# A change to a kernel

A Trainium2 kernel in Tile. Each change is traced through the code before it is run; then its result is given, and at the end why.

## The inputs

From the reference program:

~~~python
D_MODEL = 1024
BATCH = 1
SEQ = 1024
DEPTH = 2
HEAD_DIM = 64
DIFF_HEADS = D_MODEL // (4 * HEAD_DIM)
FOX_HEADS = D_MODEL // (2 * HEAD_DIM)
DIFF_QK = DIFF_HEADS * 2 * HEAD_DIM
DIFF_V = DIFF_HEADS * 2 * HEAD_DIM
FOX_QK = FOX_HEADS * HEAD_DIM
FOX_V = FOX_HEADS * HEAD_DIM
ATTN_IN_SPLIT = (DIFF_QK, DIFF_QK, DIFF_V, FOX_QK, FOX_QK, FOX_V, FOX_HEADS)
ATTN_IN_WIDTH = sum(ATTN_IN_SPLIT)
ATTN_OUT_WIDTH = DIFF_V + FOX_V
Q_BLOCK = 128
FORGET_BIAS_INIT = 3.0
RNN_BLOCK_W = 128
RNN_WIDTH = (4 * D_MODEL // 3) // RNN_BLOCK_W * RNN_BLOCK_W
RNN_BLOCKS = RNN_WIDTH // RNN_BLOCK_W
CONV_WIDTH = 4
RG_C = 8.0
D_FF = 4 * D_MODEL
PLE_DIM = 256
N_ATTN_LAYERS = (DEPTH + 1) // 2
N_REC_LAYERS = DEPTH // 2
NORM_EPS = 1e-6
SUBLN_EPS = 1e-5
kernel_name = "hybrid_diff_fox_rglru_block"
~~~

The reference program's inputs, by name, type and shape:

~~~text
x: float32 [1, 1024, 1024]
p: float32 [2, 1, 1024, 256]
ln_mix_pre: float32 [2, 1024]
ln_mix_post: float32 [2, 1024]
ln_mlp_pre: float32 [2, 1024]
ln_mlp_post: float32 [2, 1024]
mlp_w_up: float32 [2, 1024, 4096]
mlp_w_down: float32 [2, 4096, 1024]
ple_w_proj: float32 [2, 256, 1024]
ple_norm: float32 [2, 1024]
ple_w_gate: float32 [2, 1024, 1024]
attn_w_in: float32 [1, 1024, 3080]
attn_b_forget: float32 [1, 8]
attn_w_out: float32 [1, 1024, 1024]
diff_lambda_q1: float32 [1, 64]
diff_lambda_k1: float32 [1, 64]
diff_lambda_q2: float32 [1, 64]
diff_lambda_k2: float32 [1, 64]
diff_subln: float32 [1, 128]
rec_w_in: float32 [1, 1024, 2560]
rec_conv_w: float32 [1, 4, 1280]
rec_conv_b: float32 [1, 1280]
rec_wx: float32 [1, 10, 128, 128]
rec_bx: float32 [1, 1280]
rec_wa: float32 [1, 10, 128, 128]
rec_ba: float32 [1, 1280]
rec_a_param: float32 [1, 1280]
rec_w_out: float32 [1, 1280, 1024]
~~~

## The kernel

This version passes the check below. Parts that the changes do not touch are left out, as marked.

~~~python
import math
from contextlib import ExitStack
import concourse.bass as bass
import concourse.tile as tile
from concourse import bass_utils, mybir
from concourse.masks import make_identity
from concourse._compat import with_exitstack
F32 = mybir.dt.float32
F32R = mybir.dt.float32r
BF16 = mybir.dt.bfloat16
AF = mybir.ActivationFunctionType
ALU = mybir.AluOpType
PSUM = bass.MemoryType.PSUM
DRAM = bass.MemoryType.DRAM
P = 128
S = 1024
D = 1024
NT = S // P
KB = D // P
HD = 64
DH = 4
FH = 8
PD = 256
FF = 4096
RW = 1280
RB = RW // P
EPS = 1e-6
SUB_EPS = 1e-5
LAM_INIT = 0.8 - 0.6 * math.exp(-0.3 * 0)
NEG = -1.0e30
BIG = 3.0e38
WE = 1056
@with_exitstack
def tile_hybrid_trunk(
    ctx: ExitStack,
    tc: tile.TileContext,
    x, p, ln_mix_pre, ln_mix_post, ln_mlp_pre, ln_mlp_post, mlp_w_up, mlp_w_down,
    ple_w_proj, ple_norm, ple_w_gate, attn_w_in, attn_b_forget, attn_w_out,
    diff_lambda_q1, diff_lambda_k1, diff_lambda_q2, diff_lambda_k2, diff_subln,
    rec_w_in, rec_conv_w, rec_conv_b, rec_wx, rec_bx, rec_wa, rec_ba,
# ... lines 41 to 43 left out
):
    nc = tc.nc
    def f32(ap):
        return ap.bitcast(F32)
    const = ctx.enter_context(tc.tile_pool(name="const", bufs=1))
    dram = ctx.enter_context(tc.tile_pool(name="dram", bufs=1, space=DRAM))
    upool = ctx.enter_context(tc.tile_pool(name="upool", bufs=1))
    wpool = ctx.enter_context(tc.tile_pool(name="wpool", bufs=3))
    rpool = ctx.enter_context(tc.tile_pool(name="rpool", bufs=4))
    ps = ctx.enter_context(tc.tile_pool(name="ps", bufs=2, space=PSUM))
    ident = const.tile([P, P], F32, name="ident")
    make_identity(nc, ident)
    nhalf = const.tile([P, 1], F32, name="nhalf")
    nc.vector.memset(nhalf, -0.5)
    one1 = const.tile([P, 1], F32, name="one1")
    nc.vector.memset(one1, 1.0)
    def row_tile():
        return rpool.tile([P, D], F32, name="row")
    u_h = [upool.tile([P, KB, 512], F32R, name=f"uh{t}") for t in range(2)]
    u_l = [upool.tile([P, KB, 512], F32R, name=f"ul{t}") for t in range(2)]
    hD = [dram.tile([P, D], F32, name=f"hD{t}") for t in range(NT)]
    eD = [[dram.tile([P, D], F32, name=f"eD{l}_{t}") for t in range(NT)] for l in range(2)]
    def bank(tag):
        return ps.tile([P, 512], F32, name=tag, bufs=2 if tag == "tp" else 1)
    turn_ = [0]
    def any_bank():
        turn_[0] += 1
        return bank(("mm", "tp", "av", "tp")[turn_[0] % 4])
    def split(dst_h, dst_l, src):
        nc.scalar.copy(out=dst_h, in_=src)
        nc.vector.tensor_tensor(out=dst_l, in0=src, in1=f32(dst_h), op=ALU.subtract)
# ... lines 75 to 77 left out
    wcount = [0]
    def stage(src, a, n):
        raw = wpool.tile([P, WE], F32, name="wraw", bufs=2)
        pool, tag, nb = wslots[wcount[0] % len(wslots)]
        wcount[0] += 1
        wh = pool.tile([P, WE], F32R, name=tag + "h", bufs=nb)
        wl = pool.tile([P, WE], F32R, name=tag + "l", bufs=nb)
# ... lines 85 to 90 left out
        return w
    def stage_k(wap, k0, nk, c0, ncol):
        src = wap[k0 * P:(k0 + nk) * P, c0:c0 + ncol].rearrange("(k q) c -> q k c", q=P)
        return stage(src, nk, ncol)
    def stage_row(wap, r0):
        return stage_k(wap, r0, 1, 0, D)
    def mm3(dst, lh, ll, rh, rl, start, stop):
        nc.tensor.matmul(dst, lh, rh, start=start, stop=False)
        nc.tensor.matmul(dst, lh, rl, start=False, stop=False)
        nc.tensor.matmul(dst, ll, rh, start=False, stop=stop)
    def feat_group(dst, w, th):
        for kb in range(KB):
            mm3(dst, w.h[:, kb, :], w.l[:, kb, :], u_h[th][:, kb, :], u_l[th][:, kb, :],
                kb == 0, kb == KB - 1)
    def tok_group(dst, tb, pick, kbs=range(KB), lhs=None):
        th, j = divmod(tb, 4)
        sl = slice(j * P, (j + 1) * P)
        for kb in kbs:
            if lhs is None:
                lh, ll = u_h[th][:, kb, sl], u_l[th][:, kb, sl]
            else:
                lh, ll = lhs(kb, th, sl)
            rh, rl = pick(kb)
            mm3(dst, lh, ll, rh, rl, kb == kbs[0], kb == kbs[-1])
    def rms(small, junk, src, n=D, eps=EPS, scale=1.0):
        ss = small.tile([P, 1], F32, name="ss", bufs=4)
        nc.scalar.activation(out=junk, in_=src, func=AF.Square, scale=scale, accum_out=ss)
        ms = small.tile([P, 1], F32, name="ms", bufs=4)
        nc.gpsimd.tensor_scalar(out=ms, in0=ss, scalar1=1.0 / n, scalar2=eps,
                                op0=ALU.mult, op1=ALU.add)
        rs = small.tile([P, 1], F32, name="rs", bufs=4)
        nc.gpsimd.tensor_tensor(out=rs, in0=ms, in1=nhalf, op=ALU.pow)
        return rs
    def scale_gain(dst, src, rs, g):
        nc.vector.scalar_tensor_tensor(out=dst, in0=src, scalar=rs, in1=g,
                                       op0=ALU.mult, op1=ALU.mult)
    def to_u(tb, n):
        th, j = divmod(tb, 4)
        for hf in range(2):
            tp = any_bank()
            for q in range(4):
                kb = hf * 4 + q
                nc.tensor.transpose(tp[:, q * P:(q + 1) * P], n[:, kb * P:(kb + 1) * P], ident)
            dh = u_h[th][:, hf * 4:(hf + 1) * 4, j * P:(j + 1) * P]
            dl = u_l[th][:, hf * 4:(hf + 1) * 4, j * P:(j + 1) * P]
            split(dh, dl, tp.rearrange("p (k t) -> p k t", t=P))
    pend = []
    def to_u_later(tb, n):
        pend.append((tb, n))
    def need_u(tbs):
        todo = [q for q in pend if q[0] in tbs]
        pend[:] = [q for q in pend if q[0] not in tbs]
        for tb, n in todo:
            to_u(tb, n)
    def drain(keep):
        need_u([q[0] for q in pend[:max(0, len(pend) - keep)]])
    def bcast_row(dst, row):
        nc.sync.dma_start(out=dst, in_=row.broadcast_to(list(dst.shape)))
    def log_sigmoid(dst, z, work):
        shp = list(z.shape)
        def t(n):
            return work.tile(shp, F32, name=f"ls_{n}")
        az, e, d, t1, t2, acc = t("az"), t("e"), t("d"), t("t1"), t("t2"), t("acc")
# ... lines 154 to 166 left out
    cols = const.tile([P, 81], F32, name="cols")
    lsp = const.tile([P, RB], F32, name="lsp")
    nlsp = const.tile([P, RB], F32, name="nlsp")
    bfg = const.tile([P, FH], F32, name="bfg")
    neglam = const.tile([P, 1], F32, name="neglam")
    CW, CB, BX, BA, AP_, SUB = 0, 40, 50, 60, 70, 80
    rows = const.tile([81, P], F32, name="rows")
    def load_small():
        nc.sync.dma_start(out=rows[0:40, :], in_=rec_conv_w[0].rearrange("j (n q) -> (j n) q", q=P))
        for off, ap in ((CB, rec_conv_b), (BX, rec_bx), (BA, rec_ba), (AP_, rec_a_param)):
            nc.sync.dma_start(out=rows[off:off + RB, :], in_=ap[0].rearrange("(n q) -> n q", q=P))
        nc.sync.dma_start(out=rows[80:81, :], in_=diff_subln)
        bcast_row(bfg, attn_b_forget)
    def setup_small(work):
        tp = bank("tp")
        nc.tensor.transpose(tp[:, 0:81], rows, ident[0:81, 0:81])
        nc.scalar.copy(out=cols, in_=tp[:, 0:81])
        log_sigmoid(lsp, cols[:, AP_:AP_ + RB], work)
        nc.vector.tensor_scalar(out=lsp, in0=lsp, scalar1=8.0, scalar2=None, op0=ALU.mult)
        nc.vector.tensor_scalar(out=nlsp, in0=lsp, scalar1=-1.0, scalar2=None, op0=ALU.mult)
        nc.vector.tensor_scalar(out=cols[:, SUB:SUB + 1], in0=cols[:, SUB:SUB + 1],
                                scalar1=1.0 - LAM_INIT, scalar2=None, op0=ALU.mult)
        tmp = work.tile([P, 512], F32, name="st", bufs=2)
        lv = tmp[:, 0:4 * HD].rearrange("p (a d) -> p a d", d=HD)
        for i, ap in enumerate((diff_lambda_q1, diff_lambda_k1, diff_lambda_q2, diff_lambda_k2)):
            bcast_row(lv[:, i, :], ap)
        pr = tmp[:, 256:256 + HD]
        ls = tmp[:, 384:386]
        for i in range(2):
            nc.vector.tensor_tensor_reduce(out=pr, in0=lv[:, 2 * i, :], in1=lv[:, 2 * i + 1, :],
                                           scale=1.0, scalar=0.0, op0=ALU.mult, op1=ALU.add,
                                           accum_out=ls[:, i:i + 1])
        nc.scalar.activation(out=ls, in_=ls, func=AF.Exp)
        nc.vector.tensor_tensor(out=neglam, in0=ls[:, 1:2], in1=ls[:, 0:1], op=ALU.subtract)
        nc.vector.tensor_scalar(out=neglam, in0=neglam, scalar1=-LAM_INIT, scalar2=None, op0=ALU.add)
    def ple_setup(layer, work, pt_tag=("pt", 2), ph_tag="pth_", pl_tag="ptl_", hl_bufs=2):
        wt, g_ = [], []
        def one(tb):
            if not wt:
                raw = wpool.tile([P, WE], F32, name="wraw", bufs=2)
                g_.append(raw[:, 0:D])
                bcast_row(g_[0], ple_norm[layer:layer + 1, :])
                wt.extend(stage_row(ple_w_proj[layer], r) for r in range(2))
            pt = work.tile([P, PD], F32, name=pt_tag[0], bufs=pt_tag[1])
            nc.sync.dma_start(out=pt, in_=p[layer, 0, tb * P:(tb + 1) * P, :])
            tp = bank("tp")
            for q in range(2):
                nc.tensor.transpose(tp[:, q * P:(q + 1) * P], pt[:, q * P:(q + 1) * P], ident)
            ph = work.tile([P, PD], F32R, name=ph_tag, bufs=hl_bufs)
            pl = work.tile([P, PD], F32R, name=pl_tag, bufs=hl_bufs)
            split(ph, pl, tp[:, 0:PD])
            acc = ps.tile([P, D], F32, name="sc")
            for nh in range(2):
                cs = slice(nh * 512, (nh + 1) * 512)
                for k in range(2):
                    ks = slice(k * P, (k + 1) * P)
                    mm3(acc[:, cs], ph[:, ks], pl[:, ks], wt[k].h[:, 0, cs], wt[k].l[:, 0, cs],
                        k == 0, k == 1)
            e = row_tile()
            rs = rms(work, e, acc)
            scale_gain(e, acc, rs, g_[0])
            nc.sync.dma_start(out=eD[layer][tb], in_=e)
        return one
    def mixer_attention(woD):
        qD = [dram.tile([P, S], F32, name=f"qD{b}") for b in range(8)]
        kD = [dram.tile([P, S], F32, name=f"kD{b}") for b in range(8)]
        vD = [dram.tile([S, 256], F32, name=f"vD{b}") for b in range(4)]
        oD = [dram.tile([P, S], F32, name=f"oD{b}") for b in range(8)]
        offs = [P * (q * (q + 1)) // 2 for q in range(NT + 1)]
        frD = dram.tile([FH, offs[NT]], F32, name="frD")
        w_in = attn_w_in[0]
        with ExitStack() as cx:
            at = cx.enter_context(tc.tile_pool(name="at", bufs=1))
            zt = at.tile([P, NT, FH], F32, name="zt")
            upfront = [True]
            def feat_tile(c0, dst, scale):
                ws = []
                def group(th):
                    if not ws:
                        ws.append(stage_k(w_in, 0, KB, c0, P))
                    acc = any_bank() if upfront[0] else bank("mm")
                    need_u(range(th * 4, th * 4 + 4))
                    feat_group(acc, ws[0], th)
                    st = at.tile([P, 512], F32, name="st", bufs=2)
                    nc.scalar.mul(out=st, in_=acc, mul=scale)
                    nc.sync.dma_start(out=dst[:, th * 512:(th + 1) * 512], in_=st)
                return [lambda th=th: group(th) for th in range(2)]
            def tok_chunk(c0, dst, extra=0):
                n = 256 + extra
                ws = []
                def group(tb):
                    if not ws:
                        ws.extend(stage_k(w_in, 4 * i, 4, c0, n) for i in range(2))
                    acc = any_bank() if upfront[0] else bank("mm")
                    need_u([tb])
                    tok_group(acc[:, 0:n], tb,
                              lambda kb: (ws[kb // 4].h[:, kb % 4, :], ws[kb // 4].l[:, kb % 4, :]))
                    st = at.tile([P, 512], F32, name="st", bufs=2)
                    nc.scalar.copy(out=st[:, 0:256], in_=acc[:, 0:256])
                    nc.sync.dma_start(out=dst[tb * P:(tb + 1) * P, :], in_=st[:, 0:256])
                    if extra:
                        nc.vector.tensor_tensor(out=zt[:, tb, :], in0=acc[:, 256:n], in1=bfg, op=ALU.add)
                return [lambda tb=tb: group(tb) for tb in range(NT)]
            def load_dup(src, m):
                d = row_tile()
                for hf in range(2):
                    nc.sync.dma_start(out=d[hf * HD:(hf + 1) * HD, :], in_=src[m * HD:(m + 1) * HD, :])
                return d
            def load_map(blk, m):
                kd = load_dup(kD[blk], m)
                kh = at.tile([P, S], F32R, name="kh", bufs=3)
                kl = at.tile([P, S], F32R, name="kl", bufs=3)
                nc.scalar.copy(out=kh, in_=kd)
                nc.gpsimd.tensor_tensor(out=kl, in0=kd, in1=f32(kh), op=ALU.subtract)
                qd = load_dup(qD[blk], m)
                qs = at.tile([P, S], F32R, name="qs", bufs=3)
                nc.scalar.copy(out=qs, in_=qd)
                nc.gpsimd.tensor_tensor(out=qs[HD:P, :], in0=qd[HD:P, :], in1=f32(qs[HD:P, :]),
                                        op=ALU.subtract)
                return kh, kl, qs
            def load_v(c, c0):
                vr = row_tile().rearrange("q (k e) -> q k e", e=P)
                nc.sync.dma_start(out=vr, in_=vD[c].rearrange("(k q) e -> q k e", q=P)[:, :, c0:c0 + P])
                return vr
            def softmax(mp, qb, bias):
                kh, kl, qs = mp
                w = (qb + 1) * P
                sps = ps.tile([P, D], F32, name="sc")
# ... lines 295 to 299 left out
                sn = at.tile([P, S], F32, name="sn", bufs=5)
                nm = at.tile([P, 1], F32, name="nm", bufs=4)
                nc.vector.tensor_tensor_reduce(out=sn[:, :w], in0=sps[:, :w], in1=bias, scale=-1.0,
                                               scalar=BIG, op0=ALU.add, op1=ALU.min, accum_out=nm)
                z = at.tile([P, 1], F32, name="z", bufs=4)
                nc.scalar.activation(out=sn[:, :w], in_=sn[:, :w], func=AF.Exp, scale=-1.0,
                                     bias=nm, accum_out=z)
                r = at.tile([P, 1], F32, name="r", bufs=4)
                nc.vector.reciprocal(out=r, in_=z)
                return sn, r, z
            def attend(g, prob, av, terms):
                def turn(i):
# ... lines 312 to 319 left out
                    th = at.tile([P, 512], F32R, name="pth", bufs=2)
                    tl = at.tile([P, 512], F32R, name="ptl", bufs=2)
                    split(th[:, :n], tl[:, :n], tp[:, :n])
                    return th, tl
                def product(i, pt):
                    for kk in range(2):
                        kb = 2 * i + kk
                        full = not (i == g and kk == 1)
                        rc = slice(kk * 256, kk * 256 + (256 if full else P))
                        oc = slice(0, 256) if full else slice(P, 256)
                        for t, (lh, which) in enumerate(terms):
                            nc.tensor.matmul(av[:, oc], lh[:, kb, :], pt[which][:, rc],
                                             start=(kb == 0 and t == 0),
                                             stop=(kb == 2 * g + 1 and t == len(terms) - 1))
# ... lines 334 to 339 left out
            class Diff:
                def __init__(self, h, direct):
                    self.h, self.direct, self.inv = h, direct, {}
                def load(self):
                    h = self.h
                    self.bias = at.tile([P, S], F32, name="bias", bufs=2)
# ... lines 346 to 355 left out
                    self.vh = at.tile([P, NT, P], F32R, name="vh")
                    self.vl = at.tile([P, NT, P], F32R, name="vl")
                    split(self.vh, self.vl, vr)
                def scores(self, g):
                    prob = []
                    for j in range(2):
# ... lines 362 to 366 left out
                        c1 = at.tile([P, 1], F32, name="c1", bufs=4)
# ... lines 368 to 372 left out
                        r0s = at.tile([P, 1], F32, name="r0s", bufs=8)
# ... lines 374 to 376 left out
                def values(self, g, prob):
# ... lines 378 to 380 left out
                    o = at.tile([P, 256], F32, name="ot", bufs=2)
                    nc.scalar.copy(out=o, in_=av)
                    def norm():
# ... lines 384 to 386 left out
                        oq = at.tile([P, 256], F32, name="oq", bufs=2)
# ... lines 388 to 393 left out
                        def back():
# ... lines 395 to 405 left out
                            else:
                                of = at.tile([P, 256], F32, name="of", bufs=2)
# ... lines 408 to 411 left out
            class Fox:
                def __init__(self, h):
                    self.h = h
                def load(self):
                    pr, s = divmod(self.h, 2)
                    self.pr, self.s = pr, s
                    self.mn, self.lw = ((slice(0, HD), slice(HD, P)) if s == 0 else
                                        (slice(HD, P), slice(0, HD)))
                    self.mp = load_map(4 + pr, s)
                    vr = load_v(2 + pr // 2, (pr % 2) * P)
                    self.vs = at.tile([P, NT, P], F32R, name="vh" if s == 0 else "vl")
                    split(self.vs[:, :, self.mn], self.vs[:, :, self.lw], vr[:, :, s * HD:(s + 1) * HD])
                def scores(self, g):
                    prob = []
                    for j in range(2):
                        qb = 2 * g + j
                        w = (qb + 1) * P
                        b = at.tile([P, S], F32, name="bias", bufs=2)
# ... lines 430 to 439 left out
                def values(self, g, prob):
                    mn, lw = self.mn, self.lw
                    av = bank("av")[:, 0:256]
                    attend(g, prob, av, [(self.vs, 0), (self.vs, 1)])
                    tmp = at.tile([P, 256], F32, name="ot", bufs=2)
                    nc.scalar.copy(out=tmp[mn, :], in_=av[lw, :])
                    o = at.tile([P, 256], F32, name="of", bufs=2)
                    nc.vector.tensor_tensor(out=o[mn, :], in0=av[mn, :], in1=tmp[mn, :], op=ALU.add)
                    nc.sync.dma_start(out=oD[4 + self.pr][mn, g * 256:(g + 1) * 256], in_=o[mn, :])
            def forget_bias():
                lf = at.tile([P, NT, FH], F32, name="lf")
                log_sigmoid(lf, zt, at)
                fr = row_tile()
                tp = ps.tile([P, D], F32, name="sc")
# ... lines 454 to 459 left out
                for qb in range(NT):
                    w = (qb + 1) * P
                    rel = at.tile([P, S], F32, name="sn", bufs=5)
                    nc.vector.tensor_scalar(out=rel[0:FH, :w], in0=cum[0:FH, :w], scalar1=-1.0,
                                            scalar2=cum[0:FH, qb * P:qb * P + 1], op0=ALU.mult, op1=ALU.add)
                    nc.sync.dma_start(out=frD[:, offs[qb]:offs[qb] + w], in_=rel[0:FH, :w])
            def reload(blks):
                for b in blks:
                    t = row_tile()
                    nc.sync.dma_start(out=t, in_=oD[b])
                    for th in range(2):
                        cs = slice(th * 512, (th + 1) * 512)
                        split(u_h[th][:, b, :], u_l[th][:, b, :], t[:, cs])
            def feats(blk):
                c = blk * P if blk < 4 else 1536 + (blk - 4) * P
                return feat_tile(c, qD[blk], HD ** -0.5), feat_tile(c + 512, kD[blk], 1.0)
# ... lines 476 to 479 left out
            def block_work(blk):
                q, k = feats(blk)
                w = q + k
                if blk in vchunk:
                    c0, i, ex = vchunk[blk]
                    w = w + tok_chunk(c0, vD[i], extra=ex)
                return w
            q, k = feats(6)
            c0, i, ex = vchunk[6]
            v = tok_chunk(c0, vD[i], extra=ex)
            for f in v + [forget_bias] + q + k:
                f()
            upfront[0] = False
            ple = ple_setup(0, at, ("st", 2), "pth", "ptl", 2)
            def out_part():
                ws = {}
                def group(nh, tb):
                    if nh not in ws:
                        ws[nh] = [stage_k(attn_w_out[0], 4 + 2 * i, 2, nh * 512, 512) for i in range(2)]
                    acc = bank("mm")
                    tok_group(acc, tb, lambda kb: (ws[nh][(kb - 4) // 2].h[:, kb % 2, :],
                                                   ws[nh][(kb - 4) // 2].l[:, kb % 2, :]), range(4, KB))
                    st = at.tile([P, 512], F32, name="st", bufs=2)
                    nc.scalar.copy(out=st, in_=acc)
                    nc.sync.dma_start(out=woD[tb][:, nh * 512:(nh + 1) * 512], in_=st)
                return [lambda nh=nh, tb=tb: group(nh, tb) for nh in range(2) for tb in range(NT)]
# ... lines 506 to 513 left out
            def ensure(hd):
                if id(hd) not in loaded:
                    loaded.add(id(hd))
                    hd.load()
# ... lines 518 to 522 left out
                def fill(frac):
                    k = math.ceil(len(work) / max(1, left[blk] - 1) * frac)
                    for _ in range(min(k, len(work))):
                        work.pop(0)()
# ... lines 527 to 545 left out
    def mixer_recurrent(hyD):
        w_in = rec_w_in[0]
        HALO = 3
        with ExitStack() as cx:
            rp = cx.enter_context(tc.tile_pool(name="rp", bufs=1))
            g1 = ple_setup(1, rp)
            def col(off, n):
                return cols[:, off + n:off + n + 1]
            def special(**kw):
                ins = nc.scalar.activation(**kw)
                tc.stamp_issue_order_token(ins.ins, "rec_act")
            for c in range(RB // 2):
# ... lines 558 to 561 left out
                xrs = {n: rp.tile([P, HALO + S], F32, name="xr", bufs=2) for n in blks}
                order = [(n, th) for th in range(2) for n in blks] if c == 0 else \
                        [(n, th) for n in blks for th in range(2)]
                for n, th in order:
                    if th == 0:
                        nc.vector.memset(xrs[n][:, 0:HALO], 0.0)
                    need_u(range(th * 4, th * 4 + 4))
                    acc = any_bank()
                    feat_group(acc, wxr[n], th)
                    nc.scalar.copy(out=xrs[n][:, HALO + th * 512:HALO + (th + 1) * 512], in_=acc)
                for n in blks:
                    xr = xrs[n]
                    xc = rp.tile([P, S], F32, name="xc", bufs=2)
                    nc.scalar.activation(out=xc, in_=xr[:, HALO:HALO + S], func=AF.Identity,
                                         scale=col(CW + 3 * RB, n), bias=col(CB, n))
                    for j in range(3):
                        nc.vector.scalar_tensor_tensor(out=xc, in0=xr[:, j:j + S], scalar=col(CW + j * RB, n),
                                                       in1=xc, op0=ALU.mult, op1=ALU.add)
                    xcs[n] = xc
                    xh = rp.tile([P, S], F32R, name="xh", bufs=2)
                    xl = rp.tile([P, S], F32R, name="xl", bufs=2)
                    split(xh, xl, xc)
                    xhs[n] = (xh, xl)
                def gate(n):
                    w = stage_k(w_in, 0, KB, n * P, P)
                    y = rp.tile([P, S], F32, name="y", bufs=3)
                    for th in range(2):
                        acc = any_bank()
                        feat_group(acc, w, th)
                        special(out=y[:, th * 512:(th + 1) * 512], in_=acc, func=AF.Gelu_apprx_tanh)
                    ys[n] = y
                def block_gates(n):
                    wg = wpool.tile([P, WE], F32, name="wraw", bufs=2)
                    nc.sync.dma_start(out=wg[:, 0:P], in_=rec_wx[0, n])
                    nc.sync.dma_start(out=wg[:, P:2 * P], in_=rec_wa[0, n])
                    wgh = rp.tile([P, 2 * P], F32R, name="wgh", bufs=2)
                    wgl = rp.tile([P, 2 * P], F32R, name="wgl", bufs=2)
                    split(wgh, wgl, wg[:, 0:2 * P])
                    gx = rp.tile([P, S], F32, name="gx", bufs=3)
                    ga = rp.tile([P, S], F32, name="ga", bufs=2)
                    xh, xl = xhs[n]
                    for i, (dst, boff) in enumerate(((gx, BX), (ga, BA))):
                        acc = ps.tile([P, D], F32, name="sc")
                        ks = slice(i * P, (i + 1) * P)
                        for th in range(2):
                            cs = slice(th * 512, (th + 1) * 512)
                            mm3(acc[:, cs], wgh[:, ks], wgl[:, ks], xh[:, cs], xl[:, cs], True, True)
                        special(out=dst, in_=acc, func=AF.Sigmoid, bias=col(boff, n))
                    gxs[n], gas[n] = gx, ga
                if final:
                    gate(blks[0])
                    gate(blks[1])
                    block_gates(blks[0])
                    block_gates(blks[1])
                else:
                    later_gate = [blks[1]]
                    y0 = blks[0]
                    w0 = stage_k(w_in, 0, KB, y0 * P, P)
                    y = rp.tile([P, S], F32, name="y", bufs=3)
                    accs = []
# ... lines 622 to 632 left out
                for n in blks:
                    a = rp.tile([P, S], F32, name="a", bufs=2)
# ... lines 635 to 637 left out
                    m2 = rp.tile([P, S], F32, name="m2", bufs=1)
                    nc.scalar.activation(out=m2, in_=a, func=AF.Square)
                    nc.vector.scalar_tensor_tensor(out=gas[n], in0=m2, scalar=1.0, in1=gas[n],
                                                   op0=ALU.add, op1=ALU.mult)
                    nc.vector.tensor_tensor(out=gxs[n], in0=gxs[n], in1=xcs[n], op=ALU.mult)
                for n in blks:
                    special(out=gas[n], in_=gas[n], func=AF.Sqrt)
                    nc.vector.memset(gas[n][:, 0:1], 1.0)
                    nc.vector.tensor_tensor(out=gxs[n], in0=gxs[n], in1=gas[n], op=ALU.mult)
                    hs = row_tile()
                    nc.vector.tensor_tensor_scan(out=hs, data0=a_s[n], data1=gxs[n], initial=0.0,
                                                 op0=ALU.mult, op1=ALU.add)
                    nc.vector.tensor_tensor(out=hs, in0=hs, in1=ys[n], op=ALU.mult)
                    if final:
                        for th in range(2):
                            cs = slice(th * 512, (th + 1) * 512)
                            split(u_h[th][:, n - KB, :], u_l[th][:, n - KB, :], hs[:, cs])
                    else:
                        nc.sync.dma_start(out=hyD[n], in_=hs)
            for n in range(RB - KB, KB):
                t = rp.tile([P, HALO + S], F32, name="xr", bufs=2)[:, 0:S]
                nc.sync.dma_start(out=t, in_=hyD[n])
                for th in range(2):
                    cs = slice(th * 512, (th + 1) * 512)
                    split(u_h[th][:, n, :], u_l[th][:, n, :], t[:, cs])
            for tb in range(NT):
                g1(tb)
    class Main:
        def __init__(self, mp):
            self.mp = mp
            self.acc = [mp.tile([P, D], F32, name=f"acc{t}") for t in range(NT)]
            wslots.extend([(mp, "wB", 2)] * 2)
        def gain(self, row):
            g = self.mp.tile([P, D], F32, name="gain", bufs=2)
            bcast_row(g, row)
            return g
        def hrow(self, src=None):
            t = row_tile()
            if src is not None:
                nc.sync.dma_start(out=t, in_=src)
            return t
        def post(self, tb, g, src):
            h = self.hrow(src)
            junk = self.mp.tile([P, 512], F32, name="r", bufs=2).bitcast(BF16)
            a = self.acc[tb]
            rs = rms(self.mp, junk, a)
            scale_gain(a, a, rs, g)
            nc.gpsimd.tensor_tensor(out=h, in0=h, in1=a, op=ALU.add)
            return h
        def pre(self, tb, g, h):
            a = self.acc[tb]
            rs = rms(self.mp, a, h)
            scale_gain(a, h, rs, g)
            to_u_later(tb, a)
        def tok_product(self, wap, kbs, evac, lhs=None):
            for nh in range(2):
                w = {kb // 2: stage_k(wap, kb, 2, nh * 512, 512) for kb in kbs[::2]}
                for tb in range(NT):
                    acc = any_bank()
                    if nh == 0:
                        need_u([tb])
                    tok_group(acc, tb, lambda kb: (w[kb // 2].h[:, kb % 2, :], w[kb // 2].l[:, kb % 2, :]),
                              kbs, lhs)
                    if nh == 1:
                        drain(1)
                    evac(tb, nh, acc)
        def mlp(self, layer, done, ths=(0, 1)):
            NSC = FF // 512
            for c in range(NSC):
# ... lines 707 to 710 left out
                for fb, th in order:
# ... lines 712 to 717 left out
                    r = self.mp.tile([P, 512], F32, name="r", bufs=2)
                    hh = self.mp.tile([P, 512], F32R, name="hh", bufs=8)
                    hl = self.mp.tile([P, 512], F32R, name="hl", bufs=8)
# ... lines 721 to 726 left out
                for tb in range(NT):
                    th, j = divmod(tb, 4)
                    sl = slice(j * P, (j + 1) * P)
                    acc = ps.tile([P, D], F32, name="sc")
# ... lines 731 to 743 left out
        def mlp_and_ple(self, layer, last, ths=(0, 1)):
            g1 = self.gain(ln_mlp_post[layer:layer + 1, :])
            def after_mlp(tb):
                h = self.post(tb, g1, hD[tb])
                nc.sync.dma_start(out=hD[tb], in_=h)
                to_u_later(tb, h)
            self.mlp(layer, after_mlp, ths)
            g2 = None if last else self.gain(ln_mix_pre[layer + 1:layer + 2, :])
            def gate(tb, nh, acc):
                cs = slice(nh * 512, (nh + 1) * 512)
                a = self.acc[tb]
                e = self.mp.tile([P, 512], F32, name="hh", bufs=8)
                h = self.mp.tile([P, 512], F32, name="hl", bufs=8)
                nc.sync.dma_start(out=e, in_=eD[layer][tb][:, cs])
                nc.sync.dma_start(out=h, in_=hD[tb][:, cs])
                sg = self.mp.tile([P, 512], F32, name="r", bufs=2)
                nc.scalar.activation(out=sg, in_=acc, func=AF.Sigmoid)
                nc.vector.tensor_tensor(out=e, in0=e, in1=sg, op=ALU.mult)
                nc.vector.tensor_tensor(out=a[:, cs], in0=h, in1=e, op=ALU.add)
                if last:
                    nc.sync.dma_start(out=out[0, tb * P:(tb + 1) * P, cs], in_=a[:, cs])
                elif nh == 1:
                    nc.sync.dma_start(out=hD[tb], in_=a)
                    n = self.hrow()
                    rs = rms(self.mp, n, a)
                    scale_gain(n, a, rs, g2)
                    to_u_later(tb, n)
            self.tok_product(ple_w_gate[layer], range(KB), gate)
        def mix_out_split(self, layer, wap, src, part):
# ... lines 773 to 775 left out
            for tb in (4, 5, 6, 7, 0, 1, 2, 3):
                for nh in range(2):
                    cs = slice(nh * 512, (nh + 1) * 512)
                    pt = self.mp.tile([P, 512], F32, name="hh", bufs=8)
                    nc.sync.dma_start(out=pt, in_=part[tb][:, cs])
                    acc = any_bank()
                    tok_group(acc, tb, lambda kb: (w[nh][kb // 2].h[:, kb % 2, :], w[nh][kb // 2].l[:, kb % 2, :]),
                              range(4))
                    nc.vector.tensor_tensor(out=self.acc[tb][:, cs], in0=acc, in1=pt, op=ALU.add)
                drain(2)
                h = self.post(tb, g1, src(tb))
                nc.sync.dma_start(out=hD[tb], in_=h)
                self.pre(tb, g2, h)
        def mix_out(self, layer, wap, kbs, src, lhs=None):
            g1 = self.gain(ln_mix_post[layer:layer + 1, :])
            g2 = self.gain(ln_mlp_pre[layer:layer + 1, :])
            def after(tb, nh, acc):
                nc.scalar.copy(out=self.acc[tb][:, nh * 512:(nh + 1) * 512], in_=acc)
                if nh == 1:
                    h = self.post(tb, g1, src(tb))
                    nc.sync.dma_start(out=hD[tb], in_=h)
                    self.pre(tb, g2, h)
            self.tok_product(wap, kbs, after, lhs=lhs)
    with tc.tile_pool(name="start", bufs=1) as sp:
        g = sp.tile([P, D], F32, name="g0")
        xts = [sp.tile([P, D], F32, name=f"xt{t}") for t in range(NT)]
        for tb in range(NT):
            nc.sync.dma_start(out=xts[tb], in_=x[0, tb * P:(tb + 1) * P, :])
            if tb == 0:
                bcast_row(g, ln_mix_pre[0:1, :])
        load_small()
        for tb in range(NT):
            n = sp.tile([P, D], F32, name="xn", bufs=4)
            rs = rms(sp, n, xts[tb])
            scale_gain(n, xts[tb], rs, g)
            to_u(tb, n)
    woD = [dram.tile([P, D], F32, name=f"woD{t}") for t in range(NT)]
    mixer_attention(woD)
    with tc.tile_pool(name="main0", bufs=1) as mp:
        m = Main(mp)
        m.mix_out_split(0, attn_w_out[0], lambda tb: x[0, tb * P:(tb + 1) * P, :], woD)
        m.mlp_and_ple(0, False, (1, 0))
        del wslots[3:]
    hyD = [dram.tile([P, S], F32, name=f"hyD{n}") for n in range(RB)]
    mixer_recurrent(hyD)
    with tc.tile_pool(name="main1", bufs=1) as mp:
        m = Main(mp)
        extra = {}
        for n in range(RB - KB):
            t = m.hrow(hyD[n])
            for th in range(2):
                cs = slice(th * 512, (th + 1) * 512)
                hh = mp.tile([P, 512], F32R, name="hh", bufs=8)
                hl = mp.tile([P, 512], F32R, name="hl", bufs=8)
                split(hh, hl, t[:, cs])
                extra[n, th] = (hh, hl)
        m.mix_out(1, rec_w_out[0], list(range(2, RB)) + [0, 1], lambda tb: hD[tb],
                  lhs=lambda kb, th, sl: (extra[kb, th][0][:, sl], extra[kb, th][1][:, sl]) if kb < RB - KB
                  else (u_h[th][:, kb % KB, sl], u_l[th][:, kb % KB, sl]))
        m.mlp_and_ple(1, True)
_INS = ['x', 'p', 'ln_mix_pre', 'ln_mix_post', 'ln_mlp_pre', 'ln_mlp_post', 'mlp_w_up', 'mlp_w_down',
        'ple_w_proj', 'ple_norm', 'ple_w_gate', 'attn_w_in', 'attn_b_forget', 'attn_w_out',
        'diff_lambda_q1', 'diff_lambda_k1', 'diff_lambda_q2', 'diff_lambda_k2', 'diff_subln',
        'rec_w_in', 'rec_conv_w', 'rec_conv_b', 'rec_wx', 'rec_bx', 'rec_wa', 'rec_ba',
        'rec_a_param', 'rec_w_out']
_OUTS = [((1, 1024, 1024), 'float32')]
def kernel(**inputs):
# ... lines 843 to 849 left out
    for name in _INS:
        a = _np.ascontiguousarray(inputs[name])
        arrays[f"in_{name}_dram"] = a
        args.append(nc.dram_tensor(f"in_{name}_dram", a.shape, _mybir.dt.from_np(a.dtype), kind="ExternalInput").ap())
    for i, (shape, dtype) in enumerate(_OUTS):
        dt = _mybir.dt.from_np(_np.dtype(dtype))
        args.append(nc.dram_tensor(f"out_{i}_dram", shape, dt, kind="ExternalOutput").ap())
# ... lines 857 to 862 left out
~~~

## The check

Each version is built for the chip and then run in the instruction-level simulator with its race detector on. The run must end, and the outputs must be finite and agree with the reference within bounds. A version can fail by a data race, a semaphore race, a deadlock, NaN or inf, wrong values, a read of memory that it has not written, or a refusal by the build. The simulator fills memory that was never written with NaN and refuses most reads of bytes that still belong to an earlier tile. Tile gives a tile its slot at its first write; tiles of one tag take their slots in the order in which the code first writes them, while other ready work may be reordered; a deadlock over slots is found when the kernel is built.

## Change 1, to the kernel above

~~~diff
--- before.py
+++ after.py
@@ -30,6 +30,9 @@
 NEG = -1.0e30
 BIG = 3.0e38
 WE = 1056
+LEAD = 6
+NPRE = 4
+NLEAD = 8
 @with_exitstack
 def tile_hybrid_trunk(
     ctx: ExitStack,
@@ -102,7 +105,7 @@
         for kb in range(KB):
             mm3(dst, w.h[:, kb, :], w.l[:, kb, :], u_h[th][:, kb, :], u_l[th][:, kb, :],
                 kb == 0, kb == KB - 1)
-    def tok_group(dst, tb, pick, kbs=range(KB), lhs=None):
+    def tok_group(dst, tb, pick, kbs=range(KB), lhs=None, start=True, stop=True):
         th, j = divmod(tb, 4)
         sl = slice(j * P, (j + 1) * P)
         for kb in kbs:
@@ -111,7 +114,7 @@
             else:
                 lh, ll = lhs(kb, th, sl)
             rh, rl = pick(kb)
-            mm3(dst, lh, ll, rh, rl, kb == kbs[0], kb == kbs[-1])
+            mm3(dst, lh, ll, rh, rl, start and kb == kbs[0], stop and kb == kbs[-1])
     def rms(small, junk, src, n=D, eps=EPS, scale=1.0):
         ss = small.tile([P, 1], F32, name="ss", bufs=4)
         nc.scalar.activation(out=junk, in_=src, func=AF.Square, scale=scale, accum_out=ss)
@@ -199,14 +202,28 @@
         nc.scalar.activation(out=ls, in_=ls, func=AF.Exp)
         nc.vector.tensor_tensor(out=neglam, in0=ls[:, 1:2], in1=ls[:, 0:1], op=ALU.subtract)
         nc.vector.tensor_scalar(out=neglam, in0=neglam, scalar1=-LAM_INIT, scalar2=None, op0=ALU.add)
-    def ple_setup(layer, work, pt_tag=("pt", 2), ph_tag="pth_", pl_tag="ptl_", hl_bufs=2):
+    def ple_setup(layer, work, pt_tag=("pt", 2), ph_tag="pth_", pl_tag="ptl_", hl_bufs=2, own=None):
         wt, g_ = [], []
-        def one(tb):
+        def weights():
+            if own is None:
+                g_.append(wpool.tile([P, WE], F32, name="wraw", bufs=2)[:, 0:D])
+            else:
+                g_.append(work.tile([P, D], F32, name="gx", bufs=3))
+            bcast_row(g_[0], ple_norm[layer:layer + 1, :])
+            for r in range(2):
+                if own is None:
+                    w = stage_row(ple_w_proj[layer], r)
+                    wt.append((w.h[:, 0, :], w.l[:, 0, :]))
+                else:
+                    wh, wl = own()
+                    rw = wpool.tile([P, WE], F32, name="wraw", bufs=2)
+                    nc.sync.dma_start(out=rw[:, 0:D], in_=ple_w_proj[layer, r * P:(r + 1) * P, :])
+                    split(wh, wl, rw[:, 0:D])
+                    wt.append((wh, wl))
+        ready = {}
+        def prep(tb):
             if not wt:
-                raw = wpool.tile([P, WE], F32, name="wraw", bufs=2)
-                g_.append(raw[:, 0:D])
-                bcast_row(g_[0], ple_norm[layer:layer + 1, :])
-                wt.extend(stage_row(ple_w_proj[layer], r) for r in range(2))
+                weights()
             pt = work.tile([P, PD], F32, name=pt_tag[0], bufs=pt_tag[1])
             nc.sync.dma_start(out=pt, in_=p[layer, 0, tb * P:(tb + 1) * P, :])
             tp = bank("tp")
@@ -215,18 +232,23 @@
             ph = work.tile([P, PD], F32R, name=ph_tag, bufs=hl_bufs)
             pl = work.tile([P, PD], F32R, name=pl_tag, bufs=hl_bufs)
             split(ph, pl, tp[:, 0:PD])
+            ready[tb] = (ph, pl)
+        def one(tb):
+            if tb not in ready:
+                prep(tb)
+            ph, pl = ready.pop(tb)
             acc = ps.tile([P, D], F32, name="sc")
             for nh in range(2):
                 cs = slice(nh * 512, (nh + 1) * 512)
                 for k in range(2):
                     ks = slice(k * P, (k + 1) * P)
-                    mm3(acc[:, cs], ph[:, ks], pl[:, ks], wt[k].h[:, 0, cs], wt[k].l[:, 0, cs],
+                    mm3(acc[:, cs], ph[:, ks], pl[:, ks], wt[k][0][:, cs], wt[k][1][:, cs],
                         k == 0, k == 1)
             e = row_tile()
             rs = rms(work, e, acc)
             scale_gain(e, acc, rs, g_[0])
             nc.sync.dma_start(out=eD[layer][tb], in_=e)
-        return one
+        return prep, one
     def mixer_attention(woD):
         qD = [dram.tile([P, S], F32, name=f"qD{b}") for b in range(8)]
         kD = [dram.tile([P, S], F32, name=f"kD{b}") for b in range(8)]
@@ -251,9 +273,9 @@
                     nc.scalar.mul(out=st, in_=acc, mul=scale)
                     nc.sync.dma_start(out=dst[:, th * 512:(th + 1) * 512], in_=st)
                 return [lambda th=th: group(th) for th in range(2)]
-            def tok_chunk(c0, dst, extra=0):
+            def tok_chunk(c0, dst, extra=0, ws=None):
                 n = 256 + extra
-                ws = []
+                ws = [] if ws is None else ws
                 def group(tb):
                     if not ws:
                         ws.extend(stage_k(w_in, 4 * i, 4, c0, n) for i in range(2))
@@ -486,11 +508,35 @@
                 return w
             q, k = feats(6)
             c0, i, ex = vchunk[6]
-            v = tok_chunk(c0, vD[i], extra=ex)
-            for f in v + [forget_bias] + q + k:
+            gain = at.tile([P, S], F32, name="bias", bufs=2)
+            xts = {}
+            def load_x(tb):
+                xts[tb] = row_tile()
+                nc.sync.dma_start(out=xts[tb], in_=x[0, tb * P:(tb + 1) * P, :])
+            def norm_x(tb):
+                n = at.tile([P, S], F32, name="sn", bufs=5)
+                rs = rms(at, n, xts[tb])
+                scale_gain(n, xts[tb], rs, gain)
+                to_u_later(tb, n)
+                if tb + 4 < NT:
+                    load_x(tb + 4)
+            load_x(0)
+            bcast_row(gain, ln_mix_pre[0:1, :])
+            load_x(1)
+            wv = [stage_k(w_in, 4 * j, 4, c0, 256 + ex) for j in range(2)]
+            load_x(2)
+            load_x(3)
+            v = tok_chunk(c0, vD[i], extra=ex, ws=wv)
+            norm_x(0)
+            for tb in range(NT):
+                if tb + 1 < NT:
+                    norm_x(tb + 1)
+                v[tb]()
+            load_small()
+            for f in [forget_bias] + q + k:
                 f()
             upfront[0] = False
-            ple = ple_setup(0, at, ("st", 2), "pth", "ptl", 2)
+            _, ple = ple_setup(0, at, ("st", 2), "pth", "ptl", 2)
             def out_part():
                 ws = {}
                 def group(nh, tb):
@@ -548,7 +594,7 @@
         HALO = 3
         with ExitStack() as cx:
             rp = cx.enter_context(tc.tile_pool(name="rp", bufs=1))
-            g1 = ple_setup(1, rp)
+            p1, g1 = ple_setup(1, rp, own=lambda: [rp.tile([P, S], F32R, name=t, bufs=2) for t in ("xh", "xl")])
             def col(off, n):
                 return cols[:, off + n:off + n + 1]
             def special(**kw):
@@ -565,10 +611,16 @@
                 for n, th in order:
                     if th == 0:
                         nc.vector.memset(xrs[n][:, 0:HALO], 0.0)
+                    if c == 0 and th == 1 and n == blks[0]:
+                        for tb in range(NPRE):
+                            g1(tb)
                     need_u(range(th * 4, th * 4 + 4))
                     acc = any_bank()
                     feat_group(acc, wxr[n], th)
                     nc.scalar.copy(out=xrs[n][:, HALO + th * 512:HALO + (th + 1) * 512], in_=acc)
+                if c == 0:
+                    for tb in range(NPRE, NT):
+                        g1(tb)
                 for n in blks:
                     xr = xrs[n]
                     xc = rp.tile([P, S], F32, name="xc", bufs=2)
@@ -591,7 +643,7 @@
                         special(out=y[:, th * 512:(th + 1) * 512], in_=acc, func=AF.Gelu_apprx_tanh)
                     ys[n] = y
                 def block_gates(n):
-                    wg = wpool.tile([P, WE], F32, name="wraw", bufs=2)
+                    wg = rp.tile([P, 2 * P], F32, name="wg", bufs=2)
                     nc.sync.dma_start(out=wg[:, 0:P], in_=rec_wx[0, n])
                     nc.sync.dma_start(out=wg[:, P:2 * P], in_=rec_wa[0, n])
                     wgh = rp.tile([P, 2 * P], F32R, name="wgh", bufs=2)
@@ -609,9 +661,9 @@
                         special(out=dst, in_=acc, func=AF.Sigmoid, bias=col(boff, n))
                     gxs[n], gas[n] = gx, ga
                 if final:
+                    block_gates(blks[0])
                     gate(blks[0])
                     gate(blks[1])
-                    block_gates(blks[0])
                     block_gates(blks[1])
                 else:
                     later_gate = [blks[1]]
@@ -640,6 +692,7 @@
                     nc.vector.scalar_tensor_tensor(out=gas[n], in0=m2, scalar=1.0, in1=gas[n],
                                                    op0=ALU.add, op1=ALU.mult)
                     nc.vector.tensor_tensor(out=gxs[n], in0=gxs[n], in1=xcs[n], op=ALU.mult)
+                hss = {}
                 for n in blks:
                     special(out=gas[n], in_=gas[n], func=AF.Sqrt)
                     nc.vector.memset(gas[n][:, 0:1], 1.0)
@@ -647,26 +700,28 @@
                     hs = row_tile()
                     nc.vector.tensor_tensor_scan(out=hs, data0=a_s[n], data1=gxs[n], initial=0.0,
                                                  op0=ALU.mult, op1=ALU.add)
-                    nc.vector.tensor_tensor(out=hs, in0=hs, in1=ys[n], op=ALU.mult)
-                    if final:
+                    hss[n] = hs
+                    if not final:
+                        nc.vector.tensor_tensor(out=hs, in0=hs, in1=ys[n], op=ALU.mult)
+                        nc.sync.dma_start(out=hyD[n], in_=hs)
+                if final:
+                    for n in blks:
+                        nc.vector.tensor_tensor(out=hss[n], in0=hss[n], in1=ys[n], op=ALU.mult)
                         for th in range(2):
                             cs = slice(th * 512, (th + 1) * 512)
-                            split(u_h[th][:, n - KB, :], u_l[th][:, n - KB, :], hs[:, cs])
-                    else:
-                        nc.sync.dma_start(out=hyD[n], in_=hs)
+                            split(u_h[th][:, n - KB, :], u_l[th][:, n - KB, :], hss[n][:, cs])
             for n in range(RB - KB, KB):
                 t = rp.tile([P, HALO + S], F32, name="xr", bufs=2)[:, 0:S]
                 nc.sync.dma_start(out=t, in_=hyD[n])
                 for th in range(2):
                     cs = slice(th * 512, (th + 1) * 512)
                     split(u_h[th][:, n, :], u_l[th][:, n, :], t[:, cs])
-            for tb in range(NT):
-                g1(tb)
     class Main:
         def __init__(self, mp):
             self.mp = mp
             self.acc = [mp.tile([P, D], F32, name=f"acc{t}") for t in range(NT)]
             wslots.extend([(mp, "wB", 2)] * 2)
+            wcount[0] = 0
         def gain(self, row):
             g = self.mp.tile([P, D], F32, name="gain", bufs=2)
             bcast_row(g, row)
@@ -689,15 +744,30 @@
             rs = rms(self.mp, a, h)
             scale_gain(a, h, rs, g)
             to_u_later(tb, a)
-        def tok_product(self, wap, kbs, evac, lhs=None):
+        def tok_product(self, wap, kbs, evac, lhs=None, lead=0):
             for nh in range(2):
                 w = {kb // 2: stage_k(wap, kb, 2, nh * 512, 512) for kb in kbs[::2]}
+                def pick(kb):
+                    return w[kb // 2].h[:, kb % 2, :], w[kb // 2].l[:, kb % 2, :]
+                begun = {}
+                if lead and nh == 0:
+                    for tb in range(NLEAD):
+                        if tb < 4:
+                            begun[tb] = any_bank()
+                        else:
+                            if tb % 2 == 0:
+                                pair = ps.tile([P, D], F32, name="sc")
+                            begun[tb] = pair[:, (tb % 2) * 512:(tb % 2 + 1) * 512]
+                        tok_group(begun[tb], tb, pick, kbs[:lead], lhs, stop=False)
                 for tb in range(NT):
-                    acc = any_bank()
-                    if nh == 0:
-                        need_u([tb])
-                    tok_group(acc, tb, lambda kb: (w[kb // 2].h[:, kb % 2, :], w[kb // 2].l[:, kb % 2, :]),
-                              kbs, lhs)
+                    if tb in begun:
+                        acc = begun[tb]
+                        tok_group(acc, tb, pick, kbs[lead:], lhs, start=False)
+                    else:
+                        acc = any_bank()
+                        if nh == 0:
+                            need_u([tb])
+                        tok_group(acc, tb, pick, kbs, lhs)
                     if nh == 1:
                         drain(1)
                     evac(tb, nh, acc)
@@ -787,28 +857,16 @@
                 nc.sync.dma_start(out=hD[tb], in_=h)
                 self.pre(tb, g2, h)
         def mix_out(self, layer, wap, kbs, src, lhs=None):
-            g1 = self.gain(ln_mix_post[layer:layer + 1, :])
-            g2 = self.gain(ln_mlp_pre[layer:layer + 1, :])
+            g = []
             def after(tb, nh, acc):
                 nc.scalar.copy(out=self.acc[tb][:, nh * 512:(nh + 1) * 512], in_=acc)
+                if not g:
+                    g.extend(self.gain(ln[layer:layer + 1, :]) for ln in (ln_mix_post, ln_mlp_pre))
                 if nh == 1:
-                    h = self.post(tb, g1, src(tb))
+                    h = self.post(tb, g[0], src(tb))
                     nc.sync.dma_start(out=hD[tb], in_=h)
-                    self.pre(tb, g2, h)
-            self.tok_product(wap, kbs, after, lhs=lhs)
-    with tc.tile_pool(name="start", bufs=1) as sp:
-        g = sp.tile([P, D], F32, name="g0")
-        xts = [sp.tile([P, D], F32, name=f"xt{t}") for t in range(NT)]
-        for tb in range(NT):
-            nc.sync.dma_start(out=xts[tb], in_=x[0, tb * P:(tb + 1) * P, :])
-            if tb == 0:
-                bcast_row(g, ln_mix_pre[0:1, :])
-        load_small()
-        for tb in range(NT):
-            n = sp.tile([P, D], F32, name="xn", bufs=4)
-            rs = rms(sp, n, xts[tb])
-            scale_gain(n, xts[tb], rs, g)
-            to_u(tb, n)
+                    self.pre(tb, g[1], h)
+            self.tok_product(wap, kbs, after, lhs=lhs, lead=LEAD)
     woD = [dram.tile([P, D], F32, name=f"woD{t}") for t in range(NT)]
     mixer_attention(woD)
     with tc.tile_pool(name="main0", bufs=1) as mp:
@@ -821,17 +879,20 @@
     with tc.tile_pool(name="main1", bufs=1) as mp:
         m = Main(mp)
         extra = {}
-        for n in range(RB - KB):
-            t = m.hrow(hyD[n])
-            for th in range(2):
-                cs = slice(th * 512, (th + 1) * 512)
-                hh = mp.tile([P, 512], F32R, name="hh", bufs=8)
-                hl = mp.tile([P, 512], F32R, name="hl", bufs=8)
-                split(hh, hl, t[:, cs])
-                extra[n, th] = (hh, hl)
-        m.mix_out(1, rec_w_out[0], list(range(2, RB)) + [0, 1], lambda tb: hD[tb],
-                  lhs=lambda kb, th, sl: (extra[kb, th][0][:, sl], extra[kb, th][1][:, sl]) if kb < RB - KB
-                  else (u_h[th][:, kb % KB, sl], u_l[th][:, kb % KB, sl]))
+        def spilled(n, th):
+            if (n, th) not in extra:
+                t = m.hrow(hyD[n])
+                for i in range(2):
+                    hh = mp.tile([P, 512], F32R, name="hh", bufs=8)
+                    hl = mp.tile([P, 512], F32R, name="hl", bufs=8)
+                    split(hh, hl, t[:, i * 512:(i + 1) * 512])
+                    extra[n, i] = (hh, hl)
+            return extra[n, th]
+        def lhs(kb, th, sl):
+            if kb < RB - KB:
+                return [t[:, sl] for t in spilled(kb, th)]
+            return u_h[th][:, kb % KB, sl], u_l[th][:, kb % KB, sl]
+        m.mix_out(1, rec_w_out[0], list(range(2, RB)) + [0, 1], lambda tb: hD[tb], lhs=lhs)
         m.mlp_and_ple(1, True)
 _INS = ['x', 'p', 'ln_mix_pre', 'ln_mix_post', 'ln_mlp_pre', 'ln_mlp_post', 'mlp_w_up', 'mlp_w_down',
         'ple_w_proj', 'ple_norm', 'ple_w_gate', 'attn_w_in', 'attn_b_forget', 'attn_w_out',
~~~

### Trace

1. The hunks, in order.
 - Constants `LEAD = 6`, `NPRE = 4`, `NLEAD = 8`.
 - `tok_group` gains `start` and `stop`, which gate the matmul flags of a PSUM group.
 - `ple_setup` is split into `prep` and `one`. With `own`, its gain uses tag `gx` and its weights use tags `xh`/`xl`.
 - `tok_chunk` accepts preloaded weights `ws`.
 - The upfront part of `mixer_attention` now loads x rows (tag `row`), normalises them into tag `sn`, holds the gain in tag `bias`, runs the eight `v` groups, and only then calls `load_small()`.
 - `mixer_recurrent` moves the `g1` calls into `c == 0`, gives `wg` its own tag in `rp`, reorders the final gates and delays the final `hs` products.
 - `Main` resets `wcount`.
 - `tok_product` gains `lead`, with eight open groups over `mm`, `tp`, `av`, `tp` and two `sc` tiles.
 - `mix_out` loads its gains lazily.
 - The `start` pool block is removed, with its loads, norms and `load_small()`.
 - `spilled` loads `hyD` lazily.

2. `tok_group` flags. With the defaults, `start and kb == kbs[0]` equals the old expression. For lead groups, the first call covers `kbs[:6]` = 2..7 with `stop=False`, and the second covers `kbs[6:]` = 8, 9, 0, 1 with `start=False`. Each group is alone in its 2 KiB bank: four single-bank tiles, and two `sc` tiles of 4 KiB split in halves of 512 fp32. The Trainium skill's PSUM page says that a `first_mm` clears the has_written bits of its own bank and quadrants only, so no group clears another's bits. This closes on the slice `pair[:, (tb % 2) * 512:(tb % 2 + 1) * 512]`.

3. Are there enough banks for eight open groups? `mm` has 1, `av` 1, `tp` 2, and `sc` has two slots of two banks: eight in all. Four consecutive turns of `any_bank` give `mm` once, `av` once and `tp` twice, whatever the phase. While they are open, does anything else ask for a bank? For a begun `tb` there is no `need_u`, `drain` runs only at `nh == 1`, and `after` at `nh == 0` makes only a copy and gain loads. No cycle arises.

4. Weights in `tok_product`: `kbs[::2]` = 2, 4, 6, 8, 0, five staged pairs, as before. The `wslots` definition is left out; resetting `wcount[0] = 0` only moves where the rotation starts. `spilled` is first reached at kb = 0 in the second half for tb = 0. It fills four `hh`/`hl` tiles of 8, and they serve all tb at both nh. Written before read, by `split(hh, hl, ...)`.

5. Recurrent `g1`. At c = 0, before th = 1, `g1(0)` calls `prep` and `weights`. It writes one `gx` slot, two `xh` and two `xl`, all read until `g1(7)`. The convolution's own `xh`/`xl` tiles come later in the code, so they wait for release of the weight tiles, whose last reader `g1(7)` precedes them. No later tile is needed by an earlier one. `wt[k][0][:, cs]` has shape [P, 512] from [P, S]: legal. `wg` is [P, 256], written in both halves by DMA before `split`.

6. Final order: `block_gates(blks[0])` reads `xhs`, filled in the convolution loop, and does not read `ys`. The delayed product reads `hss[n]` and `ys[n]`, both written earlier; two `row` tiles are live of four. This closes.

7. Attention rows. Loads 0, 1, 2, 3 fill the four `row` slots; `norm_x(0)` then loads row 4 into the slot whose readers are the square and the scaling just traced. The last trip: `norm_x(7)` at tb = 6, with no further load, since `tb + 4 < NT` fails. `sn` has 5 slots and two `n` tiles at most are pending, because `need_u([tb])` in the group converts each. `gain` is written by `bcast_row(gain, ...)` before `norm_x(0)`. `ident` and `nhalf` are written at the top.

8. Banks in that loop: each group takes one bank for `acc` and `to_u` two more. Trip 0: `acc` takes `tp`, then `av`, `tp`. Trip 1: `mm`, then `tp`, `av`. Trip 2: `tp`, then `mm`, `tp`. The `to_u` banks are released by their `split`, and each `acc` by its evacuation, before any needed reuse. This closes.

9. What did the removed block supply besides u? It called `load_small()`, which writes `rows` and `bfg`. Its new place is after the `v[tb]()` loop. Who reads those names earlier? The group body has `if extra: nc.vector.tensor_tensor(out=zt[:, tb, :], in0=acc[:, 256:n], in1=bfg, op=ALU.add)`. The only printed write of `bfg` is `bcast_row(bfg, attn_b_forget)` inside `load_small`.

10. Is `ex` nonzero for `vchunk[6]`? The table is left out, but the passing code runs `v + [forget_bias] + q + k`, and `forget_bias` reads all of `zt` by `log_sigmoid(lf, zt, at)`. The only printed write of `zt` is that `extra` branch, and before `forget_bias` only `v` runs. So `ex` must be nonzero, or the passing version would read unwritten `zt`. The staging width agrees: `WE = 1056` = 4 × (256 + 8), with FH = 8.

11. First trip, tb = 0: VectorE reads `bfg` [128, 8] for `zt[:, 0, :]` when no instruction has been traced that writes `bfg`. The same holds at tb = 3 and tb = 7. Could Tile place the DMA first? It derives dependencies from access history in code order, so the later DMA follows the eight reads as a write after read. The read precedes the write on every schedule; `bfg` has not even had the first write that gives it a slot.

12. `rows` and `cols`: `setup_small` has no printed caller, so its place is in left-out lines and supports no finding. The `bfg` fault does not depend on it.

13. Weighing. The lead groups, the borrowed `xh`/`xl` slots and the row rotation all close. The one fault is certain and met in the first `v` group: `bfg` is read as `in1` before `load_small()` writes it. The forecast is a read of never-written memory; NaN in `zt` would be its consequence if that read were let through.

Verdict before the run: it reads memory that it has not written, or goes out of bounds (chance of passing: 4 in 100).

### Result

The version read memory that it had not written, or went out of bounds.

~~~text
RuntimeError: Attempt to read data for sbuf tensor bfg_112 (id: 16) accessed memory that's uninitialized
~~~

## Why change 1 failed

Another version passed the same check. Against the failing version:

~~~diff
--- before.py
+++ after.py
@@ -179,7 +179,6 @@
         for off, ap in ((CB, rec_conv_b), (BX, rec_bx), (BA, rec_ba), (AP_, rec_a_param)):
             nc.sync.dma_start(out=rows[off:off + RB, :], in_=ap[0].rearrange("(n q) -> n q", q=P))
         nc.sync.dma_start(out=rows[80:81, :], in_=diff_subln)
-        bcast_row(bfg, attn_b_forget)
     def setup_small(work):
         tp = bank("tp")
         nc.tensor.transpose(tp[:, 0:81], rows, ident[0:81, 0:81])
@@ -525,12 +524,16 @@
             load_x(1)
             wv = [stage_k(w_in, 4 * j, 4, c0, 256 + ex) for j in range(2)]
             load_x(2)
+            bcast_row(bfg, attn_b_forget)
             load_x(3)
             v = tok_chunk(c0, vD[i], extra=ex, ws=wv)
             norm_x(0)
+            norm_x(1)
+            need_u([0])
             for tb in range(NT):
-                if tb + 1 < NT:
-                    norm_x(tb + 1)
+                if tb + 2 < NT:
+                    norm_x(tb + 2)
+                need_u([tb + 1])
                 v[tb]()
             load_small()
             for f in [forget_bias] + q + k:
~~~

The message names `bfg_112` as read while uninitialized. In the failing version its only printed write is `bcast_row(bfg, attn_b_forget)` inside `load_small()`. The change deletes the `start` pool block, which called `load_small()` before `mixer_attention`, and calls it again only after the loop over `v[tb]()`. Each of those eight groups runs `nc.vector.tensor_tensor(out=zt[:, tb, :], in0=acc[:, 256:n], in1=bfg, op=ALU.add)` under `if extra:`. The first read, in group 0, therefore comes before any write in program order. Tile draws its dependencies from the access history, so the later DMA can only be ordered behind those reads. The deciding rule, that never-written memory may as a rule not be read, comes from the check and the message.

The repair takes the broadcast out of `load_small()` and issues it after `load_x(2)`, before the first group, so the VectorE add depends on the DMA. That cures the order. The same hunk's `norm_x(1)` and `need_u` lines only run the normalisation and the transposes of `to_u` further ahead and do not bear on the fault. In the kernel before the change, `load_small()` in the `start` block protected the same add.

A chip would be harmed too (not run): the add would take whatever bytes SBUF held there, and `forget_bias` feeds `zt` to `log_sigmoid`.

The trace in hindsight. The forecast was right. Steps 9 to 11 decided it: the removed block's `load_small()` was followed to its new place, after the reads of `bfg`. Step 10 had to infer a nonzero `ex`, since `vchunk` is left out, from the printed `log_sigmoid(lf, zt, at)` and the width `WE`; the message confirms that `bfg` was read.

Recounting `any_bank` from its first turn gives `tp`, `av`, `tp` in trip 0, `mm`, `tp`, `av` in trip 1 and `tp`, `mm`, `tp` in trip 2, as step 8 has it. No step of the trace is found false.

To carry over. When a change deletes a setup block or moves a helper call later, list every tile that the block or helper writes and find each tile's first reader in the new program order.
